# A change to a kernel

A Trainium2 kernel in raw Bass. Each change is traced through the code before it is run; then its result is given, and at the end why.

## The inputs

From the reference program:

~~~python
D_MODEL = 1024
BATCH = 1
SEQ = 256
DEPTH = 2
D_MIX = 2 * D_MODEL
SSD_WIDTH = D_MIX // 2
SSD_HEAD_DIM = 64
SSD_HEADS = SSD_WIDTH // SSD_HEAD_DIM
SSD_GROUPS = 2
SSD_STATE = 64
SSD_CONV = 4
SSD_CHUNK = 128
D_XBC = SSD_WIDTH + 2 * SSD_GROUPS * SSD_STATE
D_SSD_IN = SSD_WIDTH + D_XBC + SSD_HEADS
MLSTM_WIDTH = D_MIX // 4
MLSTM_HEAD_DIM = 128
MLSTM_HEADS = MLSTM_WIDTH // MLSTM_HEAD_DIM
MLSTM_CONV = 4
MLSTM_CHUNK = 128
D_MLSTM_IN = 2 * MLSTM_WIDTH + 2 * MLSTM_HEADS
RWKV_WIDTH = D_MIX // 4
RWKV_HEAD_DIM = 64
RWKV_HEADS = RWKV_WIDTH // RWKV_HEAD_DIM
RWKV_DECAY_RANK = 64
RWKV_AAA_RANK = 64
RWKV_GATE_RANK = 128
D_RWKV_IN = 3 * RWKV_WIDTH + RWKV_DECAY_RANK + RWKV_AAA_RANK + RWKV_GATE_RANK
D_IN = D_SSD_IN + D_MLSTM_IN + D_RWKV_IN
D_FF = 2816
FFN_HALF = 0.5
EPS = 1e-6
RWKV_GN_EPS = 64e-5
_first_inputs = first_inputs
_narrow_inputs = first_inputs
DEPTH_2 = 1
ATTN_WIDTH = D_MODEL // 2
CONV_WIDTH = D_MODEL - ATTN_WIDTH
HEAD_DIM = 64
CONV_K = 3
def setup_inputs(seed=0):
    out = dict(first_inputs(seed))
    for name, value in second_inputs(seed + 1).items():
        if name != "x":
            out[name + "_2"] = value
    return out
def setup_inputs(seed=0):
    import zlib
    import numpy as np
    out = dict(_drawn_inputs(seed))
    spreads = {}
    factors = {}
    for name, (base, spread) in spreads.items():
        noise = np.random.default_rng([zlib.crc32(name.encode()), seed]).standard_normal(out[name].shape)
        drawn = base * np.exp(spread * noise) if base else spread * noise
        out[name] = jnp.asarray(drawn.astype(out[name].dtype))
    for name, factor in factors.items():
        out[name] = (out[name] * factor).astype(out[name].dtype)
    return out
~~~

## The kernel

This version passes the check below. Parts that the changes do not touch are left out, as marked.

~~~python
from contextlib import ExitStack
import numpy as np
import concourse.bass as bass
from concourse import mybir
F32 = mybir.dt.float32
I32 = mybir.dt.int32
F32R = mybir.dt.float32r
ALU = mybir.AluOpType
ACT = mybir.ActivationFunctionType
AX = mybir.AxisListType
T = 256
D = 1024
KT = D // 128
FF = 2816
NF = FF // 128
DEPTH = 2
SLOT = 2048
NSLOT = 3
AHEAD = 3
# ... lines 20 to 23 left out
LOGW = float(-np.exp(-0.5))
def columns(spec):
    at, out = 0, {}
# ... lines 27 to 30 left out
LAYER_SPEC = [
# ... lines 32 to 36 left out
LC, LN = columns(LAYER_SPEC)
SECOND_SPEC = [
# ... lines 39 to 41 left out
SC, SN = columns(SECOND_SPEC)
CONST_SPEC = [
    ("id", 128), ("ones", 128), ("bones", 128), ("cen", 128), ("b2", 2), ("m0", 128), ("gs", 128), ("gi", 256),
    ("lm", 7 * 128), ("al", 384),
]
CC, CN = columns(CONST_SPEC)
# ... lines 48 to 71 stand in the diff
            + [SSD_X + 128 * i for i in range(8)] + [ML0 + 512 + 128 * i for i in range(4)] + [128 * i for i in range(8)])
class Signal:
    known = False
    def __init__(self, sem):
        self.sem, self.n, self.at = sem, 0, {}
    def up(self, *event):
        self.n += 1
        if event:
            self.at[event] = self.n
        return self.sem, 1
    def on(self, *event):
        return self.sem, self.at[event] if Signal.known else 1
    def last(self):
        return self.sem, self.n
    def clear(self):
        self.n, self.at = 0, {}
class Blank:
    def wait_ge(self, sem, n):
        return self
    def then_inc(self, sem, n):
        return self
    def matmul(self, *a, **k):
        return self
    def transpose(self, *a, **k):
        return self
    def activation(self, *a, **k):
        return self
    def tensor_tensor(self, *a, **k):
        return self
    def tensor_scalar(self, *a, **k):
        return self
    def scalar_tensor_tensor(self, *a, **k):
        return self
# ... lines 105 to 112 left out
    def memset(self, *a, **k):
        return self
# ... lines 115 to 118 left out
        self.do, self.passed = engine, {}
    def wait_ge(self, sem, n):
        if n > self.passed.get(id(sem), 0):
            self.passed[id(sem)] = n
            self.do.wait_ge(sem, n)
# ... lines 124 to 126 left out
        before = len(out)
# ... lines 128 to 185 left out
def hybrid_kernel(nc, xin, wst, lp, sp2, cst, out):
    ctx = ExitStack()
    with ctx:
        def sb(name, shape, dt=F32):
            return ctx.enter_context(nc.sbuf_tensor(name, shape, dt))
        def sem(name):
            return ctx.enter_context(nc.semaphore(name))
# ... lines 193 to 196 left out
        in_pe, in_act, in_dve, in_pool = sig("in_pe"), sig("in_act"), sig("in_dve"), sig("in_pool")
        w_act, w_dve, w_pool = sig("w_act"), sig("w_dve"), sig("w_pool")
        f_pe, f_act, f_dve, f_pool = sig("f_pe"), sig("f_act"), sig("f_dve"), sig("f_pool")
        p_pe, p_act, p_dve, p_pool = sig("p_pe"), sig("p_act"), sig("p_dve"), sig("p_pool")
        s_pe, s_act, s_dve, s_pool = sig("s_pe"), sig("s_act"), sig("s_dve"), sig("s_pool")
        r_pe, r_act, r_dve, r_pool = sig("r_pe"), sig("r_act"), sig("r_dve"), sig("r_pool")
        l_pe, l_act, l_dve = ([sig(f"l_{n}{j}") for j in range(4)] for n in ("pe", "act", "dve"))
        d_pe, d_act, d_dve, d_pool = sig("d_pe"), sig("d_act"), sig("d_dve"), sig("d_pool")
        o_pe, o_act, o_dve, o_pool = sig("o_pe"), sig("o_act"), sig("o_dve"), sig("o_pool")
# ... lines 206 to 209 left out
        c_dve, m_act, m_dve = sig("c_dve"), sig("m_act"), sig("m_dve")
        s_c, s_c2, s_x, s_v, s_lp, s_sp, s_out = (sem(n) for n in ("s_c", "s_c2", "s_x", "s_v", "s_lp", "s_sp", "s_out"))
        s_slot = [sem(f"s_slot{i}") for i in range(NSLOT)]
        bank = [ctx.enter_context(nc.psum_tensor(f"bank{i}", [128, 512], F32)) for i in range(8)]
        ring = sb("ring", [128, NSLOT, SLOT])
        X = sb("X", [128, KT, T])
        XN = sb("XN", [128, KT, T])
        LP = sb("LP", [128, LN])
        SP2 = sb("SP2", [128, SN])
        C = sb("C", [128, CC["gs"]])
# ... lines 220 to 223 left out
        SM = sb("SM", [128, 192])
        SQ = sb("SQ", [128, 2, T])
        ACC = sb("ACC", [128, T])
        MOD = sb("MOD", [128, 72])
        KP = sb("KP", [128, 80])
        with ExitStack() as part_a:
            def sa(name, shape, dt=F32):
                return part_a.enter_context(nc.sbuf_tensor(name, shape, dt))
            LATE = sa("LATE", [128, 16 * T])
            RV = sa("RV", [128, 2 * 2304])
            ML = sa("ML", [128, 1411])
            XP = sa("XP", [128, 3, T + 3])
# ... lines 236 to 242 stand in the diff
            COL = sa("COL", [128, 512])
            XM = sa("XM", [128, 4, T + 3])
            UP = sa("UP", [128, 3, T + 1])
            XC = sa("XC", [128, 12, T])
            RW = sa("RW", [128, 8 * T])
            Y = sa("Y", [128, 16, T])
# ... lines 249 to 255 stand in the diff
        with ExitStack() as part_b:
            def sf(name, shape, dt=F32):
                return part_b.enter_context(nc.sbuf_tensor(name, shape, dt))
            WH = sf("WH", [128, AHEAD, SLOT], F32R)
            WL = sf("WL", [128, AHEAD, SLOT], F32R)
            XNH = sf("XNH", [128, KT, T + 2], F32R)
            XNL = sf("XNL", [128, KT, T + 2], F32R)
            with ExitStack() as part_c:
                HT = part_c.enter_context(nc.sbuf_tensor("HT", [128, 3, T], F32))
                GT = part_c.enter_context(nc.sbuf_tensor("GT", [128, 2, T], F32))
                FP = part_c.enter_context(nc.sbuf_tensor("FP", [128, 4, T + 2], F32))
# ... lines 267 to 272 stand in the diff
            RV2 = sf("RV2", [128, 3072])
            XP2 = sf("XP2", [128, 3, T + 2])
# ... lines 275 to 277 left out
        ones = C[:, CC["ones"]:CC["ones"] + 128]
# ... lines 279 to 282 left out
        def lpc(name, i=0, p=slice(0, 128)):
            return LP[p, LC[name] + i:LC[name] + i + 1]
# ... lines 285 to 290 stand in the diff
        place = {key: i for i, key in enumerate(plan)}
        splits = [i for i, (name, l, what) in enumerate(plan) if in_parts(name, what)]
        turn = {i: q for q, i in enumerate(splits)}
# ... lines 294 to 305 left out
        def turn_of(name, l, what):
            return turn[place[name, l, what]]
        def used(q):
            name, l, what = plan[splits[q]]
# ... lines 310 to 317 left out
        def pool_low(q):
            if q < AHEAD:
                return False
            name, l, what = plan[splits[q - AHEAD]]
# ... lines 322 to 333 left out
        def landed(i):
            return s_slot[i % NSLOT], 16 * (i // NSLOT + 1)
        def freed(i):
# ... lines 337 to 343 stand in the diff
            if not in_turn(q, free):
                return
            n, i = width(q), splits[q]
            if q >= AHEAD and not free:
                e.wait_ge(*used(q - AHEAD))
            e.wait_ge(*landed(i))
            e.do.activation(WH[:, slot[q], 0:n], ring[:, i % NSLOT, 0:n], ACT.Copy).then_inc(*w_act.up("high", q))
# ... lines 351 to 355 left out
        def dve_low(e, q, free=False):
            if in_turn(q, free) and not pool_low(q):
                low_part(e, w_dve, q)
# ... lines 359 to 366 left out
        def dve_rsqrt(e, signal, src, n, scale, bias, at, event, floor=False):
# ... lines 368 to 436 left out
        def pe_masks(e):
            e.wait_ge(s_c2, 16 * 10)
            e.wait_ge(*f_dve.on("add", 0, KT - 1))
            for half in range(2):
                p = slice(64 * half, 64 * half + 64)
                m = e.do.matmul(bank[7][p, 0:64], K64[p, 1, :], K64[p, 0, :], start=True, stop=True)
            m.then_inc(*in_pe.up("lt0"))
        def act_masks(e):
# ... lines 445 to 450 stand in the diff
        def sums_on(f):
            if f == 0:
                return in_pool.on("sum", KT - 2), in_act.on("sq", KT - 1)
            return o_pool.on("sum", f // 2, KT - 2) if f in (1, 3) else f_pool.on("sum", f - 1, KT - 2), (
# ... lines 455 to 461 left out
        def pe_ffn(e, f):
            gu, dn, l = ffn_names(f)
            for j in range(NF):
# ... lines 465 to 475 left out
                for h in range(2):
                    for k in range(KT):
                        if j + h == 0:
                            e.wait_ge(*x_low_on(f, k))
                            if f == 0:
                                e.wait_ge(*(w_dve.on("first half") if k < 4 else low_on(q)))
# ... lines 482 to 487 stand in the diff
                    e.wait_ge(s_c, 16)
                    if f == 2:
                        e.wait_ge(*f_dve.on("add", f - 1, 6))
                    pe_rstd_sums(e, f_pe, ("sums", f), bank[6], [(ACC[:, :], SQ[:, 1, :])])
                if f < 4 and j == root_at(f) + 1:
# ... lines 493 to 495 left out
                    pe_rows(e, f_pe, ("rows", f), bank[7], row)
            for n in range(KT):
                b = bank[n]
# ... lines 499 to 504 stand in the diff
                    for k in range(11):
                        kk = 11 * h + k
                        if n == 0:
# ... lines 508 to 513 stand in the diff
            e.wait_ge(*f_dve.on("h", f, j))
            e.do.activation(HH[:, j, :], HT[:, j % 3, :], ACT.Copy).then_inc(*f_act.up("hh", f, j))
        def act_ffn(e, f):
# ... lines 517 to 523 stand in the diff
                    e.do.activation(ACC[:, :], bank[7][:, 0:T], ACT.Copy).then_inc(*f_act.up("rstd", f))
                if f == 4:
# ... lines 526 to 608 left out
        def dve_ffn(e, f):
            gu, dn, l = ffn_names(f)
            if f == 4:
                e.wait_ge(*b_act.on("xnh2", 0))
                e.do.memset(FP[:, :, 0:2], 0.0).then_inc(*f_dve.up("pads"))
# ... lines 614 to 620 stand in the diff
                if f < 4 and j == root_at(f):
                    e.wait_ge(*f_pe.on("sums", f))
# ... lines 623 to 639 left out
            for n in range(KT):
                for h in range(2):
                    if h == 1:
# ... lines 643 to 649 left out
                        if f < 4:
                            e.wait_ge(*f_act.on("xnh", f, n))
                            e.do.scalar_tensor_tensor(XNL[:, n, 0:T], X[:, n, :], next_scale(f, n), XNH[:, n, 0:T].bitcast(F32),
# ... lines 653 to 658 stand in the diff
        def pool_ffn(e, f):
# ... lines 660 to 669 stand in the diff
                if f == 3:
                    e.wait_ge(*f_act.on("sq2", n))
                    if n == 0:
                        e.do.tensor_copy(FA[:, 2, :], FA[:, 0, :]).then_inc(*f_pool.up("sum2", n))
# ... lines 674 to 679 stand in the diff
        def landed_lp(l):
# ... lines 681 to 685 left out
        def fl(x):
            return x.rearrange("p n t -> p (n t)")
        def h2(x):
            return x.rearrange("p (h t) -> p h t", h=2)
        us, r_, k_, v_ = tiles(0, 14), tiles(0, 4), tiles(4, 4), tiles(8, 4)
        lw, cu, aa, kn = (late(4 * i) for i in range(4))
        p64 = slice(0, 64)
        rate, mst, scl, w0h, a0h, oka, mid, gf1, m2 = (KP[:, a:b] for a, b in (
            (0, 1), (1, 2), (2, 14), (14, 18), (18, 22), (22, 26), (26, 42), (42, 50), (50, 54)))
        def conved(ch):
# ... lines 696 to 703 stand in the diff
            return 28 <= i < 40
# ... lines 705 to 715 left out
        def pe_proj(e, l):
            f = 2 * l
            for i in range(43):
                n, s, b = i // 2, i % 2, tile_bank(i)
                for half in range(2):
                    if i < 40 and half == 0:
                        if i < 4:
                            e.wait_ge(*f_dve.on("add", f, 2 + i))
                        elif i < 14:
                            e.wait_ge(*p_dve.on("first", l, i - 4))
                        elif i < 16:
# ... lines 727 to 734 stand in the diff
                            e.wait_ge(*landed(place["w_in", l, ("two", n)]))
                            e.wait_ge(*p_dve.on("normed", l, 4))
                    if i < 40:
                        for kt in range(4 * half, 4 * half + 4):
# ... lines 739 to 743 left out
                            else:
                                wt = ring[:, place["w_in", l, ("two", n)] % NSLOT, :]
# ... lines 746 to 748 left out
                    if half and i == 0:
                        e.wait_ge(*f_pool.on("sum", f, KT - 2))
                        e.wait_ge(*f_act.on("sq", f, KT - 1))
                        e.wait_ge(*f_dve.on("add", f, 0))
                        pe_rstd_sums(e, p_pe, ("sums", l), bank[0], [(ACC[:, :], SQ[:, 1, :])])
                    if half and i == 2:
# ... lines 755 to 769 stand in the diff
                yield
                if split_at(i):
                    act_high(e, turn_of("w_in", l, ("two", i // 2)) + AHEAD)
# ... lines 773 to 785 stand in the diff
                        e.wait_ge(*p_dve.on("xpads", l))
                    if i >= 21:
                        e.wait_ge(*p_dve.on("second", l, i - 3))
                    wn, wb, bn, nt = taps(i)
                    e.do.activation(padded(i)[:, 3:T + 3], tile_bank(i)[:, 0:T], ACT.Copy).then_inc(*p_act.up())
                    e.do.activation(conved(channel(i)), tile_bank(i)[:, 0:T], ACT.Identity, scale=lpc(wn, 3 * nt + wb), bias=lpc(bn, wb)).then_inc(
                        *p_act.up("first", l, i))
                if is_gate(i):
                    e.do.activation(Y[:, gate(i), :], tile_bank(i)[:, 0:T], ACT.Copy, scale=0.5).then_inc(*p_act.up())
# ... lines 795 to 800 stand in the diff
            e.do.tensor_tensor(UP[:, i % 3, 1:T + 1], tile_bank(i)[:, 0:T], ACC[:, :], ALU.mult).then_inc(*p_dve.up("first", l, i))
# ... lines 802 to 809 stand in the diff
                wn, wb, bn, nt = taps(i)
                e.wait_ge(*p_act.on("first", l, i))
                for tap in range(3):
                    if tap:
                        e.wait_ge(*p_dve.last())
                    e.do.scalar_tensor_tensor(o, q[:, tap:tap + T], lpc(wn, tap * nt + wb), o, ALU.mult, ALU.add).then_inc(
                        *(p_dve.up("second", l, i) if tap == 2 else p_dve.up()))
            else:
                o, q = gate(i), TT2[:, i % 3, :]
                e.wait_ge(*p_act.on("first", l, i))
                if o < 8:
                    e.do.scalar_tensor_tensor(Y[:, o, :], q, 1.0, Y[:, o, :], ALU.add, ALU.mult).then_inc(*p_dve.up("second", l, i))
                else:
                    e.do.tensor_scalar(Y[:, o, :], q, 0.5, 0.5, ALU.mult, ALU.add).then_inc(*p_dve.up("second", l, i))
        def dve_start(e, l):
            e.wait_ge(*landed_lp(l))
            e.do.memset(XM[:, :, 0:3], 0.0).then_inc(*p_dve.up())
# ... lines 827 to 832 stand in the diff
            for i in range(43):
                yield
                if split_at(i):
                    dve_low(e, turn_of("w_in", l, ("two", i // 2)) + AHEAD)
                if i == 0:
                    e.wait_ge(*p_pe.on("sums", l))
# ... lines 839 to 854 left out
                    dve_first(e, l, i)
# ... lines 856 to 900 stand in the diff
        up = UP[:, :, :].rearrange("p n t -> p (n t)")
        mq, mk, kt0, qw = up[:, 0:256], up[:, 256:512], up[:, 512:640], up[:, 640:768]
        ww, wi, emt = ML[:, 0:256], ML[:, 256:384], ML[:, 384:640]
        cT, den, vw, vt_ = ML[:, 640:768], ML[:, 768:1024], ML[:, 1024:1152], ML[:, 1152:1408]
# ... lines 905 to 1087 left out
            e.do.tensor_tensor(ex, nmm, cum, ALU.subtract).then_inc(*s_dve.up("rows", l))
# ... lines 1089 to 1156 left out
        sq_, rx_ = RV[:, 0:1024], RV[:, 1024:2048]
        e1 = YV[:, 0:1024]
        yv = YV[:, 0:1024].rearrange("p (n t) -> p n t", t=T)
        ST = YV[:, 1024:1280]
        cu4 = cu.rearrange("p n (c t) -> p n c t", c=4)
        scl3, mid4 = scl.rearrange("p (n c) -> p n c", c=3), mid.rearrange("p (n c) -> p n c", c=4)
# ... lines 1163 to 1168 stand in the diff
                s = slice(hb + 128 * j, hb + 128 * j + 128)
                if j == 0:
                    e.wait_ge(*r_act.on("wl", l))
                e.wait_ge(*p_dve.on("first", l, 10 + j))
                e.do.matmul(bank[2 + j][:, 0:T], LP[0:64, s], wl[0:64, :], start=True, stop=True).then_inc(*r_pe.up())
# ... lines 1174 to 1180 stand in the diff
                e.do.matmul(bank[2 + j][:, 0:T], LP[:, at:at + 128], gl, start=True, stop=True).then_inc(*r_pe.up("g", l, j))
            yield
            yield
            e.wait_ge(*r_act.on("g", l, 0))
            for j in range(4):
                e.wait_ge(*r_act.on("sq", l, j))
# ... lines 1187 to 1193 left out
            for j in range(4):
# ... lines 1195 to 1201 left out
                m.then_inc(*r_pe.up("bx", l, j))
                yield
# ... lines 1204 to 1226 stand in the diff
            for j in range(4):
                e.wait_ge(*r_dve.on("lw", l, j))
                e.do.activation(lw[:, j, :], lw[:, j, :], ACT.Exp).then_inc(*r_act.up("lw", l, j))
                e.do.activation(e1[:, j * T:j * T + T], cu[:, j, :], ACT.Exp).then_inc(*r_act.up())
                e.do.activation(cu[:, j, :], cu[:, j, :], ACT.Exp, scale=-1.0).then_inc(*r_act.up("cu", l, j))
            yield
# ... lines 1233 to 1252 stand in the diff
            rn = dve_rsqrt(e, r_dve, bank[2][:, 0:16], 16, 1.0, 1e-12, 8, ("keys", l), floor=True)
            e.wait_ge(*r_dve.last())
            e.do.tensor_copy(rx_.rearrange("p (n d) -> p n d", d=64), rn.unsqueeze(2).to_broadcast([128, 16, 64])).then_inc(*r_dve.up("rx", l))
# ... lines 1256 to 1263 stand in the diff
            yield
            for j in range(4):
                b = bank[2 + j]
                e.wait_ge(*r_pe.on("bx", l, j))
                e.do.tensor_tensor(Y[:, 12 + j, :], b[:, 0:T], v_[:, j, :], ALU.mult).then_inc(*r_dve.up())
                e.do.tensor_tensor(kn[:, j, :], kn[:, j, :], b[:, T:2 * T], ALU.mult).then_inc(*r_dve.up())
                e.wait_ge(*r_dve.last())
                e.do.tensor_tensor(aa[:, j, :], aa[:, j, :], kn[:, j, :], ALU.mult).then_inc(*r_dve.up("aa", l, j))
# ... lines 1272 to 1282 left out
                e.do.tensor_tensor(lw[:, j, :], cu[:, j, :], lw[:, j, :], ALU.subtract).then_inc(*r_dve.up("lw", l, j))
# ... lines 1284 to 1296 left out
        half = (slice(0, 64), slice(64, 128))
# ... lines 1298 to 1500 left out
                e.do.scalar_tensor_tensor(yv[:, j, :], bank[2 + j][:, 0:T], lpc("lw", j), GG[:, j, :], ALU.mult, ALU.mult).then_inc(
                    *r_dve.up("lw gg", l, j))
# ... lines 1503 to 1748 left out
        def pe_ahead(e, l):
            yield
# ... lines 1751 to 1758 stand in the diff
            yield
# ... lines 1760 to 1776 left out
                e.do.tensor_tensor(X[:, n, :], bank[n][:, 0:T], X[:, n, :], ALU.add).then_inc(*o_dve.up("add", l, n))
# ... lines 1778 to 1786 left out
        def dve_condition(e):
            e.wait_ge(s_sp, 16)
            e.do.tensor_copy(MOD[:, 56:64], SP2[:, SC["c"]:SC["c"] + 8]).then_inc(*m_dve.up("c"))
            e.wait_ge(*m_act.on("tanh"))
            e.do.tensor_scalar(MOD[:, 56:64], MOD[:, 56:64], 0.5, None, ALU.mult).then_inc(*m_dve.up())
            e.wait_ge(*m_dve.last())
            e.do.scalar_tensor_tensor(MOD[:, 48:56], MOD[:, 48:56], 1.0, MOD[:, 56:64], ALU.add, ALU.mult).then_inc(*m_dve.up("mod"))
        def act_condition(e):
# ... lines 1795 to 1803 stand in the diff
            e.do.tensor_scalar(fwv, fwv, 0.5, None, ALU.mult).then_inc(*m_dve.up())
            fbv = SP2[:, SC["fb"] + 22:SC["fb"] + 44]
            e.do.tensor_scalar(fbv, fbv, 0.5, None, ALU.mult).then_inc(*m_dve.up("scales"))
            e.wait_ge(*m_dve.last())
# ... lines 1808 to 1824 left out
                e.wait_ge(*(f_dve.on("add", 3, i) if i < 4 else q_act.on("tile", i - 2 if i >= 6 else i - 4)))
# ... lines 1826 to 1873 left out
        def act_bias2(e, i):
# ... lines 1875 to 1877 left out
            bias = SM[:, 168 + i % 2:169 + i % 2]
# ... lines 1879 to 1881 left out
        def dve_project2(e):
            b = bank[6]
            for i in range(24):
                yield
                if i == 0:
# ... lines 1887 to 1889 left out
                    e.wait_ge(*b_dve.last())
                    e.do.scalar_tensor_tensor(m2[:, 2:4], m2[:, 0:2], EPS, m2[:, 2:4], ALU.mult, ALU.add).then_inc(*b_dve.up())
# ... lines 1892 to 1897 stand in the diff
                if 4 <= i < 8:
                    for k in (2 * i - 8, 2 * i - 7):
# ... lines 1900 to 2002 left out
        def pe_norm2(e, i):
            b, sq = bank[6 + i], norm_squares(i)
# ... lines 2005 to 2075 left out
        def act_out2(e):
            for m in range(KT):
                e.wait_ge(*b_dve.on("add", m))
# ... lines 2079 to 2092 stand in the diff
                e.wait_ge(*b_act.on("sq", m))
                pool_sum(e, b_pool, m, ("sum", m))
# ... lines 2095 to 2104 left out
        def dve_norm_mid(e):
# ... lines 2106 to 2108 left out
            for k in range(KT):
                e.do.scalar_tensor_tensor(X[:, k, :], X2[:, k, :], g2[:, k:k + 1], bank[7][:, 0:T], ALU.mult, ALU.mult).then_inc(*b_dve.up("normed", k))
# ... lines 2111 to 2117 stand in the diff
                *b_dve.up("xnl2", k))
        def act_norm_mid(e):
            for k in range(KT):
                e.wait_ge(*b_dve.on("normed", k))
# ... lines 2122 to 2127 stand in the diff
                e.do.tensor_tensor(XNL[:, k, 0:T], X[:, k, :], XNH[:, k, 0:T].bitcast(F32), ALU.subtract).then_inc(*b_pool.up("xnl2", k))
        def dve_norm_end(e):
# ... lines 2130 to 2262 left out
        def _(engine):
            tensor(Issue(engine))
        @blk.scalar
        def _(engine):
            scalar(Issue(engine))
        @blk.vector
        def _(engine):
            vector(Issue(engine))
        @blk.gpsimd
        def _(engine):
            gpsimd(Issue(engine))
        @blk.sync
        def _(engine):
# ... lines 2276 to 2279 left out
def lay_weights(w):
    plan = blocks()
    out = np.zeros((len(plan), 128, SLOT), np.float32)
    for i, (name, l, what) in enumerate(plan):
        a = w[name][l]
        kind = what[0]
        rows = a.reshape(-1, 128, a.shape[1])
        if kind == "pair":
            half, j = a.shape[1] // 2, what[1]
# ... lines 2289 to 2308 left out
    for n, key in (("wq", "mlstm_wq"), ("wk", "mlstm_wk"), ("wv", "mlstm_wv")):
# ... lines 2310 to 2321 left out
    for n, key in (("n1", "ffn1_norm"), ("nm", "mix_norm"), ("n2", "ffn2_norm"), ("sw", "ssd_conv_w"), ("mw", "mlstm_conv_w"),
                   ("sb", "ssd_conv_b"), ("mb", "mlstm_conv_b"), ("sn", "ssd_norm"), ("mn", "mlstm_norm"),
                   ("mu", "rwkv_shift_mu"), ("w0", "rwkv_w0"), ("a0", "rwkv_a0"), ("kk", "rwkv_k_k"), ("ka", "rwkv_k_a"),
                   ("rk", "rwkv_r_k"), ("lw", "rwkv_ln_w"), ("lb", "rwkv_ln_b")):
# ... lines 2326 to 2353 left out
    def put(name, v, at=0):
# ... lines 2355 to 2390 left out
~~~

## The check

Each version is built for the chip and then run in the instruction-level simulator with its race detector on. The run must end, and the outputs must be finite and agree with the reference within bounds. A version can fail by a data race, a semaphore race, a deadlock, NaN or inf, wrong values, a read of memory that it has not written, or a refusal by the build. The simulator fills memory that was never written with NaN and refuses most reads of bytes that still belong to an earlier tile.

## Change 1, to the kernel above

~~~diff
--- before.py
+++ after.py
@@ -48,24 +48,29 @@
 IN2_ORDER = [0, 2, 1, 3, 4, 5, 6, 8, 10, 7, 9, 11]
 def in2_at(d, j):
     return 2 * IN2_ORDER.index(2 * d + j // 2) + j % 2
+ADA_UP, ADA_DOWN = (8, 14, 20), (1, 3, 5)
 def in_parts(name, what):
     return name != "w_ada_2" and not (name == "w_in" and what[1] >= EARLY)
 def blocks():
     out = []
-    def ffn(gu, dn, l):
-        out.extend((gu, l, ("pair", j)) for j in range(NF))
-        out.extend((dn, l, ("rows", n, h)) for n in range(KT) for h in range(2))
+    def ffn(f, gu, dn, l):
+        for j in range(NF):
+            out.append((gu, l, ("pair", j)))
+            if f < 4 and j in ADA_UP:
+                out.append(("w_ada_2", 0, ("two", 6 * f + ADA_UP.index(j))))
+        for n in range(KT):
+            out.append((dn, l, ("rows", n, 0)))
+            if f < 4 and n in ADA_DOWN:
+                out.append(("w_ada_2", 0, ("two", 6 * f + 3 + ADA_DOWN.index(n))))
+            out.append((dn, l, ("rows", n, 1)))
     for l in range(DEPTH):
-        ffn("ffn1_w_gate_up", "ffn1_w_down", l)
-        for n in range(20):
-            out.append(("w_in", l, ("two", n)))
-            if n >= 8:
-                out.append(("w_ada_2", 0, ("two", 12 * l + n - 8)))
+        ffn(2 * l, "ffn1_w_gate_up", "ffn1_w_down", l)
+        out.extend(("w_in", l, ("two", n)) for n in range(20))
         out.extend(("w_out", l, ("deep", n)) for n in range(KT))
-        ffn("ffn2_w_gate_up", "ffn2_w_down", l)
+        ffn(2 * l + 1, "ffn2_w_gate_up", "ffn2_w_down", l)
     out.extend(("w_in_2", 0, ("two", n)) for n in IN2_ORDER)
     out.extend(("w_out_2", 0, ("two", n)) for n in range(4))
-    ffn("w_up_2", "w_down_2", 0)
+    ffn(4, "w_up_2", "w_down_2", 0)
     return out
 SSD_X, SSD_DT, ML0, ML_IF, RW0 = 1024, 2304, 2320, 3344, 3352
 IN_TILES = ([RW0 + 128 * i for i in range(14)] + [ML0 + 128 * i for i in range(4)] + [2048, 2176]
@@ -236,7 +241,6 @@
             YV = sa("YV", [128, 1344])
             GG = sa("GG", [128, 4, T])
             MS = sa("MS", [128, 2192])
-            AD = sa("AD", [128, 2, T])
             BC = sa("BC", [128, 2, T])
             XE = sa("XE", [128, 2048])
             BIG = sa("BIG", [128, 16 * T])
@@ -249,7 +253,7 @@
         with ExitStack() as part_d:
             def sr(name, shape):
                 return part_d.enter_context(nc.sbuf_tensor(name, shape, F32R))
-            for i, q in enumerate((LATE, RV, ML, XP, YV, GG, MS, AD, BC)):
+            for i, q in enumerate((LATE, RV, ML, XP, YV, GG, MS, BC)):
                 sr(f"skip{i}", list(q.shape))
             XEr, BIGr, _, XMr, _, XCr = (sr(n, list(q.shape)) for n, q in (
                 ("XEr", XE), ("BIGr", BIG), ("skip9", COL), ("XMr", XM), ("skip10", UP), ("XCr", XC)))
@@ -267,6 +271,7 @@
                 FA = part_c.enter_context(nc.sbuf_tensor("FA", [128, 4, T], F32))
                 HH = part_c.enter_context(nc.sbuf_tensor("HH", [128, NF, T], F32R))
                 HL = part_c.enter_context(nc.sbuf_tensor("HL", [128, NF, T], F32R))
+                AD = part_c.enter_context(nc.sbuf_tensor("AD", [128, 2, T], F32))
             with ExitStack() as part_e:
                 BIG2r = part_e.enter_context(nc.sbuf_tensor("BIG2r", [128, 24 * T], F32R))
             BIG2 = sf("BIG2", [128, 24 * T])
@@ -285,6 +290,7 @@
         def spc(name, i=0):
             return SP2[:, SC[name] + i:SC[name] + i + 1]
         X2 = XN
+        own = SM[:, 172:186]
         sh1, sc1, gt1, sh2, sc2, gt2 = (MOD[:, 8 * i:8 * i + 8] for i in range(6))
         g1, g2 = MOD[:, 56:64], MOD[:, 64:72]
         plan = blocks()
@@ -337,7 +343,7 @@
             name, l, what = plan[i]
             if i in turn:
                 return low_on(turn[i])
-            return p_pool.on("ada", what[1] // 12, what[1] % 12 + 8) if name == "w_ada_2" else p_pe.on("tile", l, 2 * what[1] + 1)
+            return f_pool.on("ada", what[1] // 6, what[1] % 6) if name == "w_ada_2" else p_pe.on("tile", l, 2 * what[1] + 1)
         def in_turn(q, free):
             return q < len(splits) and (free or plan[splits[q]][0] != "w_out" or plan[splits[q - AHEAD]][0] == "w_out")
         def act_high(e, q, free=False):
@@ -445,6 +451,8 @@
             e.wait_ge(*in_pe.on("lt0"))
             e.do.activation(lt0, bank[7][:, 0:64], ACT.Copy).then_inc(*in_act.up("lt0"))
         def pool_masks(e):
+            e.do.memset(SM[:, 186:187], 0.5).then_inc(*in_pool.up())
+            e.do.memset(SM[:, 187:188], 0.5 * LOGW).then_inc(*in_pool.up())
             e.do.memset(BEGINS[:, :], 1.0).then_inc(*in_pool.up())
             e.wait_ge(*in_pool.last())
             e.do.memset(BEGINS.rearrange("p (c t) -> p c t", c=4)[:, :, 0:1], 0.0).then_inc(*in_pool.up("begins"))
@@ -482,6 +490,8 @@
                         at = k * 256 + h * 128
                         m = three(e, b[:, h * T:h * T + T], q, slice(at, at + 128), XNH[:, k, 0:T], XNL[:, k, 0:T], k == 0, k == KT - 1)
                 m.then_inc(*f_pe.up("gu", f, j))
+                if f < 4 and j in ADA_UP:
+                    pe_ada(e, f, ADA_UP.index(j))
                 if f < 4 and j == root_at(f):
                     e.wait_ge(*sums_on(f)[0])
                     e.wait_ge(*sums_on(f)[1])
@@ -499,6 +509,8 @@
                 last = 18 + n if n < 4 else 12 + n
                 if n < 6:
                     e.wait_ge(*(f_act.on("taken", f, last) if f == 4 else f_dve.on("taken", f, last)))
+                elif n == 7 and f < 4:
+                    e.wait_ge(*f_dve.on("ada", f))
                 for h in range(2):
                     q = turn_of(dn, l, ("rows", n, h))
                     e.wait_ge(*low_on(q))
@@ -508,6 +520,33 @@
                             e.wait_ge(*f_pool.on("hl", f, kk))
                         m = three(e, b[:, 0:T], q, slice(k * 128, k * 128 + 128), HH[:, kk, :], HL[:, kk, :], kk == 0, kk == NF - 1)
                     m.then_inc(*f_pe.up("dn", f, n, h))
+                if f < 4 and n in ADA_DOWN:
+                    pe_ada(e, f, 3 + ADA_DOWN.index(n))
+        def pe_ada(e, f, n):
+            e.wait_ge(*f_pool.on("ada", f, n))
+            for s in range(2):
+                at = 256 + 2 * n + s
+                m = e.do.matmul(bank[7][:, at:at + 1], AD[:, n % 2, 128 * s:128 * s + 128], ones[:, 0:1], start=True, stop=True)
+            m.then_inc(*f_pe.up("ada", f, n))
+        def dve_ada(e, f):
+            e.wait_ge(*f_pe.on("ada", f, 5))
+            at = SC["bada"] + 12 * f
+            e.do.tensor_tensor(MOD[:, 12 * f:12 * f + 12], bank[7][:, 256:268], SP2[:, at:at + 12], ALU.add).then_inc(*f_dve.up("ada", f))
+        def pool_ada(e, f, n):
+            at = place["w_ada_2", 0, ("two", 6 * f + n)]
+            wt = ring[:, at % NSLOT, :]
+            e.wait_ge(*landed(at))
+            e.wait_ge(*m_dve.on("mod"))
+            for p in range(4):
+                q = wt.rearrange("p (k n) -> p k n", k=KT)[:, 2 * p:2 * p + 2, :]
+                e.do.tensor_tensor(q, q, MOD[:, 48 + 2 * p:50 + 2 * p].unsqueeze(2).to_broadcast([128, 2, 256]), ALU.mult).then_inc(*f_pool.up())
+            for p in range(1, 4):
+                e.wait_ge(*f_pool.last())
+                e.do.tensor_tensor(wt[:, 0:512], wt[:, 0:512], wt[:, 512 * p:512 * p + 512], ALU.add).then_inc(*f_pool.up())
+            if n >= 2:
+                e.wait_ge(*f_pe.on("ada", f, n - 2))
+            e.wait_ge(*f_pool.last())
+            e.do.tensor_tensor(AD[:, n % 2, :], wt[:, 0:256], wt[:, 256:512], ALU.add).then_inc(*f_pool.up("ada", f, n))
         def next_scale(f, n):
             return gf1[:, n:n + 1] if f == 3 else lpc("n1" if f == 1 else "nm", n)
         def act_hidden(e, f, j):
@@ -517,7 +556,7 @@
             gu, dn, l = ffn_names(f)
             for j in range(NF):
                 act_high(e, turn_of(gu, l, ("pair", j)) + AHEAD)
-                if f == 0 and j == 8:
+                if f == 0 and j == 3:
                     act_condition(e)
                 if f < 4 and j == root_at(f) + 1:
                     e.wait_ge(*f_pe.on("rows", f))
@@ -614,7 +653,7 @@
                 e.wait_ge(*f_dve.last())
             for j in range(NF):
                 dve_low(e, turn_of(gu, l, ("pair", j)) + AHEAD)
-                if f == 0 and j == 8:
+                if f == 0 and j == 3:
                     dve_condition(e)
                 if f < 4 and j < root_at(f):
                     continue
@@ -653,6 +692,8 @@
                                                    ALU.mult, ALU.subtract).then_inc(*f_dve.up("xnl", f, n))
                     q = turn_of(dn, l, ("rows", n, h)) + AHEAD
                     dve_low(e, q)
+                if n == 6 and f < 4:
+                    dve_ada(e, f)
         def pool_hidden(e, f, j):
             e.wait_ge(*f_act.on("hh", f, j))
             e.do.tensor_tensor(HL[:, j, :], HT[:, j % 3, :], HH[:, j, :].bitcast(F32), ALU.subtract).then_inc(*f_pool.up("hl", f, j))
@@ -660,10 +701,14 @@
             gu, dn, l = ffn_names(f)
             for j in range(NF):
                 pool_low_part(e, turn_of(gu, l, ("pair", j)) + AHEAD)
+                if f < 4 and j + 3 in ADA_UP:
+                    pool_ada(e, f, ADA_UP.index(j + 3))
                 if j >= 2:
                     pool_hidden(e, f, j - 2)
             pool_hidden(e, f, NF - 2)
             pool_hidden(e, f, NF - 1)
+            if f < 4:
+                pool_ada(e, f, 3)
             for n in range(KT):
                 e.wait_ge(*f_act.on("sq", f, n))
                 pool_sum(e, f_pool, n, ("sum", f, n))
@@ -674,6 +719,8 @@
                     elif n < KT - 1:
                         e.wait_ge(*f_pool.last())
                         e.do.tensor_tensor(FA[:, 2, :], FA[:, 2, :], FA[:, n % 2, :], ALU.add).then_inc(*f_pool.up("sum2", n))
+                if f < 4 and n in (0, 2):
+                    pool_ada(e, f, 4 + n // 2)
                 for h in range(2):
                     q = turn_of(dn, l, ("rows", n, h)) + AHEAD
                     pool_low_part(e, q)
@@ -696,8 +743,6 @@
             return XC[:, ch, :] if ch < 8 else BC[:, ch - 8, :] if ch < 10 else XC[:, ch - 2, :]
         def tile_bank(i):
             return bank[2 + i % 4] if i < 14 else bank[i % 2]
-        def ada_at(i):
-            return (i - 4) // 2 if i % 2 == 0 and i >= 20 else None
         def is_conv(i):
             return 14 <= i < 28
         def is_gate(i):
@@ -727,8 +772,6 @@
                             e.wait_ge(*p_act.on("rstd", l))
                         else:
                             e.wait_ge(*p_act.on("first", l, i - 2))
-                            if ada_at(i - 2) is not None:
-                                e.wait_ge(*p_dve.on("ada", l, ada_at(i - 2)))
                         if n < EARLY:
                             e.wait_ge(*low_on(turn_of("w_in", l, ("two", n))))
                         else:
@@ -755,15 +798,6 @@
                         e.wait_ge(*p_dve.on("rstd", l))
                         e.wait_ge(*f_dve.on("add", f, 1))
                         pe_rows(e, p_pe, ("rows", l), bank[1], row)
-                    if half and ada_at(i) is not None:
-                        n = ada_at(i)
-                        if i >= 40:
-                            e.wait_ge(*p_act.on("first", l, 38))
-                            e.wait_ge(*p_dve.on("ada", l, n - 1))
-                        e.wait_ge(*p_pool.on("ada", l, n))
-                        for s in range(2):
-                            m = e.do.matmul(bank[0][:, 256 + s:257 + s], AD[:, n % 2, 128 * s:128 * s + 128], ones[:, 0:1], start=True, stop=True)
-                        m.then_inc(*p_pe.up("ada", l, n))
                     yield
         def act_proj(e, l):
             for i in range(43):
@@ -773,13 +807,15 @@
                 if i == 2:
                     e.wait_ge(*p_pe.on("rows", l))
                     e.do.activation(ACC[:, :], bank[1][:, 0:T], ACT.Copy).then_inc(*p_act.up("rstd", l))
+                if i == 2:
+                    act_own(e, l, 0)
+                if 2 <= i < 15:
+                    act_own(e, l, i - 1)
                 if is_conv(i - 2):
                     e.wait_ge(*p_dve.on("second", l, i - 2))
                     e.do.activation(TT2[:, (i - 2) % 3, :], conved(channel(i - 2)), ACT.Tanh).then_inc(*p_act.up("third", l, i - 2))
                 if is_conv(i) or is_gate(i):
                     e.wait_ge(*p_pe.on("tile", l, i))
-                    if ada_at(i) is not None:
-                        e.wait_ge(*p_pe.on("ada", l, ada_at(i)))
                 if is_conv(i):
                     e.wait_ge(*p_dve.on("start", l))
                     if i >= 18:
@@ -795,6 +831,9 @@
                     e.wait_ge(*p_dve.on("fourth" if i < 31 else "second", l, i - 3))
                     e.do.activation(TT2[:, i % 3, :], tile_bank(i)[:, 0:T], ACT.Tanh, scale=0.5).then_inc(*p_act.up("first", l, i))
                 yield
+        def act_own(e, l, i):
+            e.wait_ge(*p_dve.on("first", l, i))
+            e.do.activation(us[:, i, :], UP[:, i % 3, 1:T + 1], ACT.Copy, scale=own[:, i:i + 1]).then_inc(*p_act.up("own", l, i))
         def dve_first(e, l, i):
             e.wait_ge(*p_pe.on("tile", l, i))
             e.wait_ge(*p_act.on("rstd", l))
@@ -802,8 +841,8 @@
         def dve_second(e, l, i):
             if i < 14:
                 o = us[:, i, :]
-                e.wait_ge(*p_pool.on("sub", l, i))
-                e.do.scalar_tensor_tensor(o, o, lpc("mu", i), UP[:, i % 3, 1:T + 1], ALU.mult, ALU.add).then_inc(*p_dve.up("second", l, i))
+                e.wait_ge(*p_act.on("own", l, i))
+                e.do.scalar_tensor_tensor(o, UP[:, i % 3, 0:T], lpc("mu", i), o, ALU.mult, ALU.add).then_inc(*p_dve.up("second", l, i))
             elif i < 28:
                 ch, q = channel(i), padded(i)
                 o = conved(ch)
@@ -827,6 +866,7 @@
             e.do.memset(UP[:, :, 0:1], 0.0).then_inc(*p_dve.up())
             for i in range(3):
                 e.do.memset(RW[64:128, i * T:i * T + T], 0.0).then_inc(*p_dve.up())
+            e.do.tensor_scalar(own, LP[:, LC["mu"]:LC["mu"] + 14], -1.0, 1.0, ALU.mult, ALU.add).then_inc(*p_dve.up())
             e.do.tensor_scalar(LP[:, LC["sw"]:LC["sn"]], LP[:, LC["sw"]:LC["sn"]], 0.5, None, ALU.mult).then_inc(*p_dve.up("start", l))
             e.wait_ge(*p_dve.last())
         def dve_proj(e, l):
@@ -856,45 +896,12 @@
                 if i == 13:
                     e.wait_ge(*p_pe.on("tile", l, 13))
                     e.do.memset(XP[:, :, 0:3], 0.0).then_inc(*p_dve.up("xpads", l))
-                if ada_at(i) is not None:
-                    n = 12 * l + ada_at(i) - 8
-                    e.wait_ge(*p_pe.on("ada", l, ada_at(i)))
-                    if i < 40:
-                        e.wait_ge(*p_act.on("first", l, i))
-                    e.do.tensor_tensor(MOD[:, 2 * n:2 * n + 2], bank[0][:, 256:258], SP2[:, SC["bada"] + 2 * n:SC["bada"] + 2 * n + 2],
-                                       ALU.add).then_inc(*p_dve.up("ada", l, ada_at(i)))
-                yield
-        def pool_sub(e, l, i):
-            e.wait_ge(*p_dve.on("first", l, i))
-            e.do.tensor_tensor(us[:, i, :], UP[:, i % 3, 0:T], UP[:, i % 3, 1:T + 1], ALU.subtract).then_inc(*p_pool.up("sub", l, i))
+                yield
         def pool_proj(e, l):
             for step in range(86):
                 i, odd = step // 2, step % 2
                 if odd and split_at(i):
                     pool_low_part(e, turn_of("w_in", l, ("two", i // 2)) + AHEAD)
-                if odd and i == 2:
-                    pool_sub(e, l, 0)
-                if odd and 2 <= i < 15:
-                    pool_sub(e, l, i - 1)
-                n, p = (step - 8) // 4, (step - 4) % 4
-                if p == 0 and 8 <= n < 20:
-                    wt = ring[:, place["w_ada_2", 0, ("two", 12 * l + n - 8)] % NSLOT, :]
-                    if n >= 10:
-                        e.wait_ge(*p_pe.on("ada", l, n - 2))
-                    e.wait_ge(*p_pool.last())
-                    e.do.tensor_tensor(AD[:, n % 2, :], wt[:, 0:256], wt[:, 256:512], ALU.add).then_inc(*p_pool.up("ada", l, n))
-                n = (step - 4) // 4
-                if 8 <= n < 20:
-                    at = place["w_ada_2", 0, ("two", 12 * l + n - 8)]
-                    wt = ring[:, at % NSLOT, :]
-                    q = wt.rearrange("p (k n) -> p k n", k=KT)[:, 2 * p:2 * p + 2, :]
-                    e.wait_ge(*landed(at))
-                    e.wait_ge(*m_dve.on("mod"))
-                    e.do.tensor_tensor(q, q, MOD[:, 48 + 2 * p:50 + 2 * p].unsqueeze(2).to_broadcast([128, 2, 256]),
-                                       ALU.mult).then_inc(*p_pool.up())
-                    if p:
-                        e.wait_ge(*p_pool.last())
-                        e.do.tensor_tensor(wt[:, 0:512], wt[:, 0:512], wt[:, 512 * p:512 * p + 512], ALU.add).then_inc(*p_pool.up())
                 yield
         cum, ex, nmm, z, ab, sft, li, gr = (RW[0:64, i * T:i * T + T] for i in range(8))
         cum2, ex2, nmm2 = (RW[:, i * T:i * T + T] for i in range(3))
@@ -1163,6 +1170,7 @@
         def chunks(x):
             return x.rearrange("p n (c t) -> p (n c) t", c=4)
         wl, gl = us[:, 12, :], us[:, 13, :]
+        halves, rates = SM[:, 186:187], SM[:, 187:188]
         def pe_rwkv(e, l):
             hb = LC["lora"]
             for j in range(4):
@@ -1174,7 +1182,7 @@
                 e.wait_ge(*r_pe.last())
                 e.do.matmul(bank[2 + j][:, T:2 * T], LP[64:128, s], wl[64:128, :], start=True, stop=True).then_inc(*r_pe.up("lora", l, j))
             yield
-            e.wait_ge(*r_dve.on("gl", l))
+            e.wait_ge(*r_act.on("gl", l))
             for j in range(4):
                 e.wait_ge(*r_act.on("lora", l, j))
                 at = LC["gup"] + 128 * j
@@ -1204,23 +1212,37 @@
             yield
         def act_rwkv(e, l):
             e.wait_ge(*p_dve.on("second", l, 13))
+            e.wait_ge(*in_pool.on("begins"))
             e.do.activation(wl[0:64, :], wl[0:64, :], ACT.Tanh).then_inc(*r_act.up("wl", l))
-            e.do.activation(gl, gl, ACT.Tanh, scale=0.5).then_inc(*r_act.up("gl", l))
+            e.do.activation(gl, gl, ACT.Tanh, scale=0.5).then_inc(*r_act.up())
+            e.wait_ge(*r_act.last())
+            e.do.activation(gl, gl, ACT.Identity, scale=0.5, bias=halves).then_inc(*r_act.up("gl", l))
             e.wait_ge(*r_dve.on("a0h", l))
             for j in range(4):
                 e.wait_ge(*r_pe.on("lora", l, j))
                 e.do.activation(lw[:, j, :], bank[2 + j][:, 0:T], ACT.Tanh, scale=0.5, bias=w0h[:, j:j + 1]).then_inc(*r_act.up())
                 e.do.activation(aa[:, j, :], bank[2 + j][:, T:2 * T], ACT.Tanh, scale=0.5, bias=a0h[:, j:j + 1]).then_inc(*r_act.up("lora", l, j))
+                e.wait_ge(*r_act.last())
+                e.do.activation(lw[:, j, :], lw[:, j, :], ACT.Identity, scale=0.5 * LOGW, bias=rates).then_inc(*r_act.up("rate", l, j))
             yield
             for j in range(4):
                 e.wait_ge(*r_pe.on("g", l, j))
                 e.do.activation(GG[:, j, :], bank[2 + j][:, 0:T], ACT.Copy).then_inc(*r_act.up("g", l, j))
             yield
             for j in range(4):
-                e.wait_ge(*r_dve.on("kn", l, j))
-                e.do.activation(sq_[:, j * T:j * T + T], kn[:, j, :], ACT.Square).then_inc(*r_act.up("sq", l, j))
-            yield
-            for _ in range(7):
+                e.do.activation(sq_[:, j * T:j * T + T], k_[:, j, :], ACT.Square, scale=lpc("kk", j)).then_inc(*r_act.up("sq", l, j))
+            e.do.activation(fl(aa), fl(aa), ACT.Identity, scale=0.5, bias=halves).then_inc(*r_act.up("aa", l))
+            yield
+            for j in range(4):
+                e.do.activation(kn[:, j, :], k_[:, j, :], ACT.Copy, scale=lpc("kk", j)).then_inc(*r_act.up("kn", l, j))
+            yield
+            for j in range(4):
+                e.wait_ge(*r_pe.on("keys", l))
+                e.wait_ge(*r_act.last())
+                e.do.activation(sq_[:, j * T:j * T + T], aa[:, j, :], ACT.Identity, scale=lpc("ka", j), bias=oka[:, j:j + 1]).then_inc(
+                    *r_act.up("key", l, j))
+            yield
+            for _ in range(5):
                 yield
             e.wait_ge(*r_dve.on("scl", l))
             e.do.activation(scl, scl, ACT.Exp).then_inc(*r_act.up("scl", l))
@@ -1233,20 +1255,12 @@
         def dve_rwkv(e, l):
             e.do.tensor_scalar(w0h, LP[:, LC["w0"]:LC["w0"] + 4], 0.5, None, ALU.mult).then_inc(*r_dve.up())
             e.do.tensor_scalar(a0h, LP[:, LC["a0"]:LC["a0"] + 4], 0.5, None, ALU.mult).then_inc(*r_dve.up("a0h", l))
-            e.wait_ge(*r_act.on("gl", l))
-            e.do.tensor_scalar(gl, gl, 0.5, 0.5, ALU.mult, ALU.add).then_inc(*r_dve.up("gl", l))
-            yield
-            e.wait_ge(*r_act.on("lora", l, 3))
-            e.do.tensor_scalar(fl(lw), fl(lw), 0.5 * LOGW, 0.5 * LOGW, ALU.mult, ALU.add).then_inc(*r_dve.up())
-            e.wait_ge(*r_dve.last())
-            e.wait_ge(*in_pool.on("begins"))
+            e.do.tensor_scalar(oka, LP[:, LC["ka"]:LC["ka"] + 4], -1.0, 1.0, ALU.mult, ALU.add).then_inc(*r_dve.up())
+            yield
             for j in range(4):
+                e.wait_ge(*r_act.on("rate", l, j))
                 e.do.tensor_tensor_scan(cu[:, j, :], BEGINS[:, :], lw[:, j, :], 0.0, ALU.mult, ALU.add).then_inc(*r_dve.up("cu", l))
             yield
-            e.do.tensor_scalar(fl(aa), fl(aa), 0.5, 0.5, ALU.mult, ALU.add).then_inc(*r_dve.up())
-            e.do.tensor_scalar(oka, LP[:, LC["ka"]:LC["ka"] + 4], -1.0, 1.0, ALU.mult, ALU.add).then_inc(*r_dve.up())
-            for j in range(4):
-                e.do.tensor_scalar(kn[:, j, :], k_[:, j, :], lpc("kk", j), None, ALU.mult).then_inc(*r_dve.up("kn", l, j))
             yield
             yield
             e.wait_ge(*r_pe.on("keys", l))
@@ -1256,8 +1270,7 @@
             yield
             for j in range(4):
                 q = sq_[:, j * T:j * T + T]
-                e.do.tensor_scalar(q, aa[:, j, :], lpc("ka", j), oka[:, j:j + 1], ALU.mult, ALU.add).then_inc(*r_dve.up())
-                e.wait_ge(*r_dve.last())
+                e.wait_ge(*r_act.on("key", l, j))
                 e.do.tensor_tensor(k_[:, j, :], k_[:, j, :], q, ALU.mult).then_inc(*r_dve.up())
                 e.wait_ge(*r_dve.last())
                 e.do.scalar_tensor_tensor(q, r_[:, j, :], lpc("rk", j), k_[:, j, :], ALU.mult, ALU.mult).then_inc(*r_dve.up("rk", l))
@@ -1751,8 +1764,6 @@
             for n in range(2):
                 e.wait_ge(*low_on(out_turn(l, n)))
                 e.wait_ge(*p_act.on("first", l, 38 + n))
-                if n == 0:
-                    e.wait_ge(*p_dve.on("ada", l, 19))
                 pe_out_part(e, l, n, 0, 12)
                 yield
             yield
@@ -1795,9 +1806,8 @@
             e.wait_ge(*m_dve.on("c"))
             e.do.activation(MOD[:, 48:56], MOD[:, 56:64], ACT.Tanh, scale=0.5).then_inc(*m_act.up("tanh"))
         def dve_scales(e):
-            e.wait_ge(*p_dve.on("ada", 1, 19))
+            e.wait_ge(*f_dve.on("ada", 2))
             e.do.scalar_tensor_tensor(g1, sc1, 1.0, SP2[:, SC["gm"]:SC["gm"] + 8], ALU.add, ALU.mult).then_inc(*m_dve.up())
-            e.do.scalar_tensor_tensor(g2, sc2, 1.0, SP2[:, SC["gf"]:SC["gf"] + 8], ALU.add, ALU.mult).then_inc(*m_dve.up())
             e.wait_ge(*m_dve.last())
             e.do.tensor_tensor(gf1, g1, SP2[:, SC["fn"]:SC["fn"] + 8], ALU.mult).then_inc(*m_dve.up())
             fwv = SP2[:, SC["fw"]:SC["fw"] + 132].rearrange("p (k n) -> p k n", k=3)[:, :, 22:44]
@@ -1892,6 +1902,8 @@
                     e.wait_ge(*b_dve.last())
                     dve_rsqrt(e, b_dve, m2, 4, 1.0, 0.0, 152, ("rstd",))
                 if i == 2:
+                    e.wait_ge(*f_dve.on("ada", 3))
+                    e.do.scalar_tensor_tensor(g2, sc2, 1.0, SP2[:, SC["gf"]:SC["gf"] + 8], ALU.add, ALU.mult).then_inc(*m_dve.up("g2"))
                     dve_tile2(e, 0)
                 if i >= 2:
                     dve_tile2(e, i - 1)
@@ -2079,14 +2091,14 @@
                 if m >= 2:
                     e.wait_ge(*b_pool.on("sum", m - 2))
                 e.do.activation(SQ[:, m % 2, :], X2[:, m, :], ACT.Square).then_inc(*b_act.up("sq", m))
-                if m % 2:
+                if m in (1, 3):
                     act_high(e, turn_of("w_out_2", 0, ("two", m // 2)) + AHEAD)
         def dve_out2(e):
             for m in range(KT):
                 e.wait_ge(*b_pe.on("out", m))
                 e.do.scalar_tensor_tensor(X2[:, m, :], bank[m % 6][:, 0:T], gt1[:, m:m + 1], X2[:, m, :], ALU.mult, ALU.add).then_inc(
                     *b_dve.up("add", m))
-                if m % 2 and m < 7:
+                if m in (1, 3):
                     dve_low(e, turn_of("w_out_2", 0, ("two", m // 2)) + AHEAD)
         def pool_out2(e):
             for m in range(KT):
@@ -2111,7 +2123,8 @@
                 if k % 2 and k > 1:
                     x_low2(e, k - 3)
             x_low2(e, KT - 2)
-            dve_low(e, turn_of("w_out_2", 0, ("two", 3)) + AHEAD)
+            for n in (2, 3):
+                dve_low(e, turn_of("w_out_2", 0, ("two", n)) + AHEAD)
         def x_low2(e, k):
             e.wait_ge(*b_act.on("xnh2", k))
             e.do.scalar_tensor_tensor(XNL[:, k, 0:T], X[:, k, :], sh2[:, k:k + 1], XNH[:, k, 0:T].bitcast(F32), ALU.add, ALU.subtract).then_inc(
@@ -2122,6 +2135,8 @@
                 e.do.activation(XNH[:, k, 0:T], X[:, k, :], ACT.Identity, bias=sh2[:, k:k + 1]).then_inc(*b_act.up("xnh2", k))
                 if k % 2:
                     e.do.activation(X[:, k, :], X[:, k, :], ACT.Identity, bias=sh2[:, k:k + 1]).then_inc(*b_act.up("x", k))
+            for n in (2, 3):
+                act_high(e, turn_of("w_out_2", 0, ("two", n)) + AHEAD)
         def pool_norm_mid(e):
             for k in range(1, KT, 2):
                 e.wait_ge(*b_act.on("x", k))
~~~

### Trace

1. Hunks in order.
   - `blocks()`: `w_ada_2` moves from the `w_in` blocks into FFNs 0..3, six blocks each.
   - Buffers: `AD` moves from part_a to the end of part_c, so XE..Y shift down 512 words. The skip list follows.
   - `own = SM[:, 172:186]`; constants in SM 186 and 187.
   - `freed` uses `f_pool "ada"`.
   - `pe_ada`/`dve_ada`/`pool_ada` use bank 7 columns 256..267, MOD, ring and AD. `condition` moves to j == 3.
   - The old ada code and its waits leave the projection. `pool_sub` becomes `act_own`.
   - RWKV affine steps move from VectorE to ScalarE, with `gl`, `kn`, `key`, `rate` and `oka` rearranged.
   - `dve_scales` waits `ada 2`; `g2` is computed later behind `ada 3`.
   - The `turn_of("w_out_2", 0, ("two", n)) + AHEAD` splits for n = 2, 3 move to norm_mid (VectorE's n = 3 already stood there).

2. Index coverage. FFN f has blocks `6 * f + n`, n = 0..5, so 24 blocks. Columns are `256 + 2 * n + s`: 256..257 for n=0, 266..267 for n=5. `dve_ada` reads 256:268 into MOD 12f..12f+11, so f=0..3 fills 0..47. The products read MOD 48:56, outside that range. Values close.

3. Space and aliases, in fp32 words from the common base.
   - part_b: WH 0..6144, WL ..12288, XNH ..14352, XNL ..16416.
   - part_c: HT ..17184, GT ..17696, FP ..18728, FA ..19752, HH ..25384, HL ..31016, AD 31016..31528.
   - part_a: MS ends 15464, BC 15976, XE 18024, BIG 22120, COL 22632, XM 23668, UP 24443, XC 27520, RW 29568, Y 33664.
   - The total falls, and AD lies inside Y.

   Can Pool write AD for f=1 while Y is still being read? The first `pool_ada` is at j=5, behind `pool_hidden` j=2, which waits `hh`, produced from gate/up matmuls that follow the output matmuls on PE. MATMULs complete in program order, as the Trainium skill's tensor engine page says. Closed. The next Y writes follow projection tiles, which follow the last AD matmul.

4. XE now overlaps the end of XNL. XNH/XNL serve the early tiles; the printed projection writes to part_a are us, XP, UP, XM, RW, conv outputs and Y. The definition of `tiles` is left out, so the place of `us` cannot be computed. UP and XM remain inside HH as before the shift (UP was 24184..24955).

5. Bank 7: can `pe_ada` at j=8 collide with ScalarE's `activation(ACC, bank[7][:, 0:T])`? Different columns do not help; the PSUM page makes bank × quadrant the hazard. Gate/up appears to use six banks: the down banks below 6 wait `taken` 18..21 and 16..17. At j=8 PE would then depend on hidden tile 2, whose work needs `rstd`. The exact wait is left out, but this closes on that reuse. At n=7, `f_dve.on("ada", f)` stands before the accumulation, so neither the read nor the `start=True` bit clear meets it. `dve_ada` runs after n=6 and needs only ada 5, issued after dn 5: no cycle.

6. Ring, gate/up. Plan: pair 0..8, ada0, pair 9. Pool at j=5 may split pair 8, then takes ada0 (block 9), whose slot needs block 6 freed, split at j=3. `m_dve "mod"` comes from j=3, where ScalarE and VectorE exchange `c` and `tanh`. Order closes, given that the SP2 load is not queued behind later weights; that line is left out.

7. Ring, down. Let ada3 = a: (1,1)=a+1, (2,0)=a+2, (2,1)=a+3, (3,0)=a+4, ada4=a+5. `pool_ada(e, f, 3)` comes right after the split of (1,0): closed. `pool_ada(…4)` is called at n=0 before the h loop. Its landing needs block a+2 = (2,0) freed, split at n=0, h=1. Would Pool wait on its own later split? Only if `pool_low` is true for (1,1) or (2,0). If VectorE splits them it does so at its n=0, without waiting for ada4. For ada5 = a+10 at n=2, the needed splits are (3,1) and (4,0), again at n=2. The body of `pool_low` is left out, so this is a real possible deadlock with no printed line showing it.

8. AD double buffer: n=2 waits `f_pe ada 0`, n=5 waits ada 3. n=0 of the next FFN follows hidden steps behind PE's earlier work. Ring slots are released by Pool's last read, and PE reads only AD. In `pool_ada` each dependent add waits `f_pool.last()`. Closed.

9. `act_own`: `own` is written in `dve_start`, before p_dve "start" and "first". At i=2 ScalarE first issues rstd, then waits first 0 and first 1; first 0 waits rstd, already issued. At i=14 it takes own 13. `dve_second` waits own i before finishing us, and UP[i%3] is reused after that second. (1−mu)·u + mu·prev equals the former expression. `Copy` gets a per-partition scale; the ScalarE page allows pointer scales. Does ScalarE overwrite FA while Pool sums? Pool sums FA only at `f == 3`, after both projections with `act_own`. Closed.

10. SM 172..187 lies within 192. The visible bias use is 168..169. The rsqrt at 152 with n=4 has its scratch left out; four groups of four would end at 168.

11. RWKV front. `halves` and `rates` precede "begins" on the same semaphore, awaited before use. gl: Tanh, wait last, Identity; PE now waits `r_act gl`. For each j the `last` wait covers both lw and aa before `rate`. VectorE lost its own "begins" wait, but `rate` follows ScalarE's wait on it: transitive.

12. RWKV keys. sq reads k_ after second 13. The aa affine follows the j=3 wait. `key` waits PE "keys" before overwriting sq_, and `last` covers aa. VectorE waits `key j`, a higher r_act count than all `kn` and `aa`, so reading kn after bx is ordered, and so is overwriting k_.

   Is `oka` ordered with ScalarE's bias read? ScalarE waits `a0h`, one increment before oka. PE "keys" shows no VectorE wait. Four yields separate the two, in which interleaved strands wait later VectorE increments, and VectorE is strict FIFO. The interleaving lines are left out, so a possible race remains.

13. Yields: ScalarE reaches `scl` after 3+7=10 before, and 5+5=10 now. VectorE's segments keep their count. Lanes stay aligned.

14. Tail: `dve_scales` needs sc1 = MOD 8..15, complete after f=1. g2 needs 32..39, complete after f=3, and `ada 3` is awaited. g2 is read in norm_mid after many VectorE waits. The splits of the turns AHEAD of w_out_2 n=0,1 come at m=1,3 and those AHEAD of n=2,3 at norm_mid, each once on both engines, before FFN 4.

15. Weighing. Nothing printed is certain to fail. First possible fault: the ring deadlock of step 7, then the oka race of step 12. The riskiest new access, bank 7 shared by ada columns and the down accumulation, is closed by `e.wait_ge(*f_dve.on("ada", f))`. The forecast is a pass, with deadlock the main alternative.

Verdict before the run: it passes the check (chance of passing: 64 in 100).

### Result

The version failed with a data race.

~~~text
RaceCondition: Single-core race (core 0)
WRITE(XNL) without proper synchronization with prior op READ(XEr) which is PE instruction #3700, but this WRITE is only synchronized with PE instructions through #3685.
Prior Instruction I-4118 :  PE Matmult out=[dt.float32@bank7_set:[[512, 128], [1, 256]]] in=[dt.float32r@XEr_set:[[2048, 128], [1, 256]], dt.float32r@WL_set+2048:[[6144, 128], [1, 128]]] start_tensor_calc=False stop_tensor_calc=False tile_size=(128, 128) tile_position=(0, 0) 
Current Instruction I-18214 : DVE TensorScalarPtr wait:S[o_act]>=14 out=[dt.float32r@XNL_set+1548:[[2064, 128], [1, 256]]] in=[dt.float32@X_set+1536:[[2048, 128], [1, 256]], dt.float32@LP_set+3606:[[3744, 128], [1, 1]], dt.float32@XNH_set+1548:[[2064, 128], [1, 256]]] op0=AluOpType.mult reverse0=False op1=AluOpType.subtract reverse1=False apply_transpose=False is_tensor_scalar_addr=False is_scalar_tensor_tensor=True is_tensor_tensor_scan=False negate_second_output=False  update:S[o_dve]++1
~~~

## Trying a fix

VectorE's write at `XNL_set+1548` (row 6, since 6 × 258 = 1548) overlaps PE read #3700 of `XEr`, columns 0..255; VectorE is ordered only through PE #3685. The writer is likely the left-out residual-split code after the output projection, while bank 7 is still accumulating. XNL occupies words 14352..16416, row 6 15900..16156. Removing the 512-word `AD` from part_a and the part_d skips moved XE and `XEr` from 16488..18536 to 15976..18024, so row 6 now meets the read at 15976..16232, and row 7 overlaps too. One repair is to place XE past XNL again in both stacks. A 512-word gap in AD's old place restores every later address. Waiting for bank 7 would change a left-out schedule, and moving AD back would put it on live XNL.

~~~diff
--- before.py
+++ after.py
@@ -242,4 +242,5 @@
             GG = sa("GG", [128, 4, T])
             MS = sa("MS", [128, 2192])
+            GAP = sa("GAP", [128, 2, T])
             BC = sa("BC", [128, 2, T])
             XE = sa("XE", [128, 2048])
@@ -254,5 +255,5 @@
             def sr(name, shape):
                 return part_d.enter_context(nc.sbuf_tensor(name, shape, F32R))
-            for i, q in enumerate((LATE, RV, ML, XP, YV, GG, MS, BC)):
+            for i, q in enumerate((LATE, RV, ML, XP, YV, GG, MS, GAP, BC)):
                 sr(f"skip{i}", list(q.shape))
             XEr, BIGr, _, XMr, _, XCr = (sr(n, list(q.shape)) for n, q in (
~~~

All part_a and part_d addresses return to those of the passing kernel: XE starts at 16488, past XNL's end at 16416, and Y ends at 34176, the former total. AD stays in part_c at 31016..31528, inside Y at 30080..34176, now over Y tiles 3 to 5 instead of 5 to 7; the same projection-tile waits order their writes. Remaining risks are the unprinted ring and `oka` orders and faults after this stop. Chance of passing: 83 in 100.

The patched version passed the check.

The run confirms that restoring the former addresses removes the reported race and exposes no further fault in the check; it was not run on a chip. The patch cures the fault without adding order. It gives up the 512 words that the change had saved in part_a, so Y ends at 34176 instead of 33664. AD stays in part_c, and the moved ada work stays. Naming the writer's stage rested on left-out lines, as the try said.

## Why change 1 failed

The deciding rule is the message's: a write must be ordered after an earlier read of the same bytes. The Trainium skill's overview likewise calls unsynchronised concurrent access to one memory a real hazard. Before the change, `XNL` ended at 16416 and `XE` began at 16488, 72 words later (words of `BC` in part_a), so the two accesses were disjoint and no wait between them was needed. A chip could be harmed too, with a matmul reading overwritten operand data (not run).

The trace in hindsight. Step 4 went wrong. It stated "XE now overlaps the end of XNL", then closed the matter by listing early-tile readers and projection writes. It never asked who reads `XEr`, an F32R view made for matmul, while `XNL` is refilled for the next FFN. Step 3's addresses were right and gave the 440 shared words. With the need of FFN 1 for a fresh `XNL` after `o_dve` "add", they made this the leading suspect. The stage's own reads and writes are left out, so the exact pair could not be named.

Step 15 then dropped the overlap and ranked bank 7 as riskiest. Its ring deadlock (step 7) and `oka` race (step 12) sit in lines that the patched version keeps. That version built, ended and drew no report, so the check met neither. For `oka`, it was not run on a chip.

To carry over. When a buffer is removed, moved or resized in one of several scopes that reuse the same SBUF, list each pair of tensors that newly overlaps and, for each, check in both directions that the last reads and writes of one are ordered before the next write of the other. A smaller total does not close this.
